# A change to a kernel

A Trainium2 kernel in Tile. Each change is traced through the code before it is run; then its result is given, and at the end why.

## The inputs

From the reference program:

~~~python
D_MODEL = 1024
BATCH = 1
SEQ = 1024
DEPTH = 1
CHUNK = 64
N_META = 16
Q_BLOCK = 128
SB_HEADS = 8
SB_HEAD_DIM = 64
SB_WIDTH = SB_HEADS * SB_HEAD_DIM
SB_SCALE = SB_HEAD_DIM ** -0.5
HG_HEADS = 4
HG_KEY_DIM = 128
HG_VAL_DIM = 128
HG_KEY_WIDTH = HG_HEADS * HG_KEY_DIM
HG_VAL_WIDTH = HG_HEADS * HG_VAL_DIM
HG_SCALE = HG_KEY_DIM ** -0.5
N_BRANCH = 2
SPLIT_SIZES = (SB_WIDTH, SB_WIDTH, SB_WIDTH, SB_WIDTH,
               HG_KEY_WIDTH, HG_KEY_WIDTH, HG_VAL_WIDTH, HG_VAL_WIDTH,
               D_MODEL, D_MODEL)
IN_COLS = sum(SPLIT_SIZES)
EPS = 1e-6
kernel_name = "hybrid_stickbreak_hgrn2_block"
_drawn_inputs = setup_inputs
def setup_inputs(seed: int = 0) -> dict:
    key = jax.random.key(seed)
    ks = jax.random.split(key, 10)
    f32 = jnp.float32
    x = jax.random.normal(ks[0], (BATCH, SEQ, D_MODEL), f32)
    meta = jax.random.normal(ks[1], (N_META, D_MODEL), f32)
    norm_g = 1.0 + 0.02 * jax.random.normal(ks[2], (DEPTH, D_MODEL), f32)
    w_in = jax.random.normal(ks[3], (DEPTH, D_MODEL, IN_COLS), f32) * D_MODEL ** -0.5
    w_sb_out = jax.random.normal(ks[4], (DEPTH, SB_WIDTH, D_MODEL), f32) * SB_WIDTH ** -0.5
    w_hg_out = jax.random.normal(ks[5], (DEPTH, HG_VAL_WIDTH, D_MODEL), f32) * HG_VAL_WIDTH ** -0.5
    w_out = jax.random.normal(ks[6], (DEPTH, D_MODEL, D_MODEL), f32) * D_MODEL ** -0.5
    hg_norm_g = 1.0 + 0.02 * jax.random.normal(ks[7], (DEPTH, HG_VAL_WIDTH), f32)
    hg_lb_logits = 0.1 * jax.random.normal(ks[8], (DEPTH + 1, HG_KEY_WIDTH), f32)
    final_norm_g = 1.0 + 0.02 * jax.random.normal(ks[9], (D_MODEL,), f32)
    return {"x": x, "meta": meta, "norm_g": norm_g, "w_in": w_in, "w_sb_out": w_sb_out,
            "w_hg_out": w_hg_out, "w_out": w_out, "hg_norm_g": hg_norm_g,
            "hg_lb_logits": hg_lb_logits, "final_norm_g": final_norm_g}
def setup_inputs(seed=0):
    import zlib
    import numpy as np
    out = dict(_drawn_inputs(seed))
    spreads = {}
    factors = {'meta': 4.542,
     'norm_g': 5.076,
     'hg_norm_g': 8.0,
     'hg_lb_logits': 8.0,
     'final_norm_g': 2.851}
    for name, (base, spread) in spreads.items():
        noise = np.random.default_rng([zlib.crc32(name.encode()), seed]).standard_normal(out[name].shape)
        drawn = base * np.exp(spread * noise) if base else spread * noise
        out[name] = __import__('jax').numpy.asarray(drawn.astype(out[name].dtype))
    for name, factor in factors.items():
        out[name] = (out[name] * factor).astype(out[name].dtype)
    return out
~~~

## The kernel

This version passes the check below. Parts that the changes do not touch are left out, as marked.

~~~python
from contextlib import ExitStack
import concourse.bass as bass
import concourse.tile as tile
from concourse import mybir
from concourse.masks import make_identity
from concourse._compat import with_exitstack
F32 = mybir.dt.float32
F32R = mybir.dt.float32r
U8 = mybir.dt.uint8
AF = mybir.ActivationFunctionType
ALU = mybir.AluOpType
PSUM = bass.MemoryType.PSUM
P = 128
D = 1024
NC = D // P
SEQ = 1024
NM = 16
L = SEQ + NM
NB = SEQ // P
EPS = 1e-6
LEAD_A = 4000.0
LEAD_B = 2000.0
FRONT = 0.6
HP = 200
SH = 2
SL = 2
CUT = 8
HT = 512
NSLOT = 7
SB_SCALE = 64 ** -0.5
HG_SCALE = 128 ** -0.5
C_Q, C_K, C_V, C_SG, C_HQ, C_HF, C_HI, C_HG, C_GS, C_GH = (
    0, 512, 1024, 1536, 2048, 2560, 3072, 3584, 4096, 5120)
REAL = [(NM, 512), (NM + 512, 512)]
FULL = [(0, 348), (348, 346), (694, 346)]
QUART = [(0, 256), (256, 256), (512, 256), (768, 272)]
N_GS = 6
WS = 456
FILL = (2, 1, 1, 2)
@with_exitstack
def block_kernel(ctx: ExitStack, tc: tile.TileContext, x, meta, norm_g, w_in, w_sb_out,
                 w_hg_out, w_out, hg_norm_g, hg_lb_logits, final_norm_g, out):
    nc = tc.nc
    V, S, G, T = nc.vector, nc.scalar, nc.gpsimd, nc.tensor
    base = ctx.enter_context(tc.tile_pool(name="sb", bufs=1))
    psum = ctx.enter_context(tc.tile_pool(name="ps", bufs=1, space=PSUM))
    dram = ctx.enter_context(tc.tile_pool(name="dr", bufs=1, space=bass.MemoryType.DRAM))
    uid = [0]
    def nm(s):
        uid[0] += 1
        return f"{s}_{uid[0]}"
    BUFS = {"wr": 2, "wh": 2, "wl": 2, "stk": 6, "q": 2, "ab": 4, "v": 4, "pt": 2, "wt": 2, "y": 4, "ve": 2,
            "s4": 5, "st": 3, "sg": 3, "xb": 9, "sq": 2,  "pw": NSLOT, "su": 2, "co": 2, "ch": 1, "x11": 1}
    PB = {"acc": 3, "z": 2, "tr": 2, "av": 1}
    HOME = ("ident", "mhalf", "lbl", "hgg", "s4", "uh", "ul", "wr", "wh", "wl", "sg", "ones", "lb", "lbd", "omlb")
    here = [base]
    def sb(tag, shape, dt=F32):
        p = base if tag in HOME else here[-1]
        return p.tile(shape, dt, tag=tag, name=nm(tag), bufs=BUFS.get(tag, 1))
    def ps(tag):
        return psum.tile([P, 512], F32, tag=tag, name=nm(tag), bufs=PB[tag])
    def kept(name, shape, dt=F32):
        return dram.tile(shape, dt, tag=name, name=nm(name))
    def phase(name):
        return tc.tile_pool(name=name, bufs=1, reuse_waits="tile")
    ident = sb("ident", [P, P])
# ... lines 67 to 69 left out
    S.activation(sb("s4", [P, 8]), mhalf, AF.Square)
    def rsqrt_mean(ss, n, width):
        r = sb("s4", [P, 8])
        G.tensor_scalar(r[:, :width], ss, 1.0 / n, EPS, op0=ALU.mult, op1=ALU.add)
        G.tensor_tensor(r[:, :width], r[:, :width], mhalf[:, :width], op=ALU.pow)
        return r
    half_rows = []
    def fetch_w(src, col, chunks):
        if chunks > NC // 2:
            raw = sb("wr", [P, NC, P])
        else:
            if not half_rows:
                t = sb("wl", [P, 2, NC // 2, P])
                half_rows.extend((t[:, 0], t[:, 1]))
            half_rows.reverse()
            raw = half_rows[0]
        nc.sync.dma_start(raw[:, :chunks], src[:, col:col + P].rearrange("(c p) n -> p c n", p=P))
        return raw
    def load_w(src, col, chunks, raw=None, tags=("wh", "wl"), eng=G):
        if raw is None:
            raw = fetch_w(src, col, chunks)
# ... lines 91 to 110 left out
    SUM = {}
# ... lines 112 to 122 left out
    FIRST = [C_HI + P * h for h in range(4)]
# ... lines 124 to 140 left out
    def stats(b):
        v = blk[b]
        rows, ss, r = v["rows"], sb("s4", [P, 8]), sb("s4", [P, 8])
        sq = sb("sq", [P, D + 1], mybir.dt.bfloat16)
        S.activation(sq[:rows], eps_x[b][:rows], AF.Square, scale=D ** -0.5, accum_out=ss[:rows, 0:1])
        v["ss"], v["r"] = ss, r
    def root(b):
        v = blk[b]
        rows, ss, r = v["rows"], v["ss"], v["r"]
        G.tensor_tensor(r[:rows, 0:1], ss[:rows, 0:1], mhalf[:rows, 0:1], op=ALU.pow)
    def scaled(b):
        v = blk[b]
        rows, xs = v["rows"], xbs[b]
        for cs in ((slice(0, 512), slice(512, D)) if b < 2 else (slice(0, D),)):
            V.scalar_tensor_tensor(xs[:rows, cs], xs[:rows, cs], v["r"][:rows, 0:1], gbc[:rows, cs],
                                   op0=ALU.mult, op1=ALU.mult)
    def turned(b, c4):
        v = blk[b]
        rows = v["rows"]
        tp = ps(("tr", "z")[b % 2]).rearrange("p (c n) -> p c n", c=4)
        for c in range(4):
            T.transpose(tp[:, c, :rows], xbs[b][:rows, (c4 * 4 + c) * P:(c4 * 4 + c + 1) * P], ident[:rows, :rows])
        v["tp", c4] = tp[:, :, :rows]
    def part_of(b, c4):
        v = blk[b]
        return slice(c4 * 4, c4 * 4 + 4), slice(v["t0"], v["t0"] + v["rows"])
    def high_part(b, c4):
        cs, tt = part_of(b, c4)
        S.activation(uh[:, cs, tt], blk[b]["tp", c4], AF.Copy)
    def low_part(b, c4):
        cs, tt = part_of(b, c4)
        V.tensor_tensor(ul[:, cs, tt], blk[b]["tp", c4], uh[:, cs, tt].bitcast(F32), op=ALU.subtract)
    def whole(b, c4):
        v = blk[b]
        v["x"] = xbs[b].rearrange("p (c n) -> p c n", c=NC)
        S.activation(v["x"][:, c4 * 4:c4 * 4 + 4, :v["rows"]], v["tp", c4], AF.Copy)
    FURTHER = {}
    def further(b):
        lo, hi = (NM if b == 0 else 0), blk[b + 4]["rows"]
# ... lines 180 to 183 left out
        V.tensor_tensor(x11, x12, x11, op=ALU.subtract)
        V.tensor_tensor(x12, x22, x12, op=ALU.subtract)
        V.tensor_tensor(x22, x22, x11, op=ALU.subtract)
        V.tensor_tensor(x21, x21, x22, op=ALU.subtract)
# ... lines 188 to 190 left out
    def group(src, col, chunks, pieces, operand, evac, begin=None, after=(), w=None, fetch=None):
        return dict(src=src, col=col, chunks=chunks, pieces=pieces, operand=operand, evac=evac, begin=begin,
                    after=list(after), w=w, fetch=fetch)
    def u_operand(c, t0, n):
        return uh[:, c, t0:t0 + n], ul[:, c, t0:t0 + n]
    def proj(col, pieces, evac, begin=None, after=()):
        return group(w_in[0], col, NC, pieces, u_operand, evac, begin, after)
    def ensure(g):
        if "quanta" not in g and g["w"] is None:
            if g["fetch"]:
                g["fetch"]()
            g["w"] = load_w(g["src"], g["col"], g["chunks"])
    def piece_quanta(g, t0, n, first):
# ... lines 204 to 206 left out
            def emit():
                if k0 == 0:
                    first()
                    box["acc"] = ps("acc")
                acc = box["acc"][:, :n]
                h, lo = g["w"]
                for k in range(k0, k1):
                    c, part = divmod(k, 3)
                    a = (h, h, lo)[part][:, c]
                    b = g["operand"](c, t0, n)[(0, 1, 0)[part]]
                    T.matmul(acc, a, b, start=(k == 0), stop=(k == total - 1))
                if k1 == total:
                    g["evac"](acc, t0, n)
            return (max(n, 256) * (k1 - k0) / 2.4, emit)
        return [quantum(k, k + 3) for k in range(0, total, 3)]
    def stream(groups, nxt=None):
        q, pend = [], []
        for i, g in enumerate(groups):
            if "quanta" in g:
                q, pend = q + pend + g["quanta"], []
                continue
            follow = groups[i + 1] if i + 1 < len(groups) else nxt
            def first(g=g, follow=follow, state=[]):
                if not state:
                    state.append(1)
                    ensure(g)
                    if g["begin"]:
                        g["begin"]()
                    if follow is not None:
                        ensure(follow)
            qs = []
            for t0, n in g["pieces"]:
                qs += piece_quanta(g, t0, n, first)
            late, pend = pend, g["after"]
            for k, x in enumerate(late):
                qs.insert(4 + 3 * k, x)
            q += qs
        return q + pend
    def emit_all(q):
        for _, fn in q:
            fn()
    fillq = []
    done = [0.0, 0.0]
    def interleave(steps, lead=0.0):
        for _, fill in steps:
            fillq.extend(fill)
        for main, fill in steps:
            base = done[1]
            done[1] += sum(w for w, _ in fill)
            total = sum(w for w, _ in main)
            span = done[1] - base
            m = 0.0
            for w, fn in main:
                fn()
                m += w
                target = base + span * m / total + lead
                while fillq and done[0] < target:
                    fw, ff = fillq.pop(0)
                    ff()
                    done[0] += fw
    def keep_raw(to):
        def ev(acc, t0, n):
            c = sb("sg", [P, 512])
            S.activation(c[:, :n], acc, AF.Copy)
            nc.scalar.dma_start(to[:, t0:t0 + n], c[:, :n])
        return ev
# ... lines 273 to 277 left out
    def high_w(i):
        raw = raws[i]
        h, lo = (w3[:, 0], w3[:, 1]) if i == 2 else (sb("wh", [P, NC, P], F32R), sb("wl", [P, NC, P], F32R))
        first_w[i] = h, lo
        for c in range(0, NC, SH):
            S.activation(h[:, c:c + SH], raw[:, c:c + SH], AF.Copy)
    def low_w(i, c):
        h, lo = first_w[i]
        cs = slice(c * SL, c * SL + SL)
        V.tensor_tensor(lo[:, cs], raws[i][:, cs], h[:, cs].bitcast(F32), op=ALU.subtract)
        if c == 3 and i == 0:
            raws.append(fetch_w(w_in[0], FIRST[2], NC))
    def piece(g, k):
        t0, n = QUART[k]
        acc = formed[g, k] = ps("acc")[:, :n]
        h, lo = first_w[g]
        for part in range(3):
            for c in range(NC):
                T.matmul(acc, (h, h, lo)[part][:, c], (uh, ul, uh)[part][:, c, t0:t0 + n], start=(part == c == 0),
                         stop=(part == 2 and c == NC - 1))
    def kept_piece(g, k):
        raw_out[g](formed[g, k], *QUART[k])
    def further_high(b, k):
        src, h, low, ts = FURTHER[b, k]
        V.tensor_copy(h[:, :, ts], src)
    def further_high_s(b, k):
        src, h, low, ts = FURTHER[b, k]
        formed["high"] = S.activation(h[:, :, ts], src, AF.Copy)
    def further_low(b, k):
        src, h, low, ts = FURTHER[b, k]
        formed["low"] = V.tensor_tensor(low[:, :, ts], src, h[:, :, ts].bitcast(F32), op=ALU.subtract)
    STEPS = dict(S=stats, r=root, D=scaled, T=turned, H=high_part, L=low_part, R=whole, w=high_w, v=low_w, P=piece, E=kept_piece, X=further,
                 Y=further_high, y=further_high_s, Z=further_low)
# ... lines 311 to 337 left out
    def out_q(p, hf, c):
        cs = slice(hf * HT, (hf + 1) * HT)
        h, lo = sb("ch", [P, HT], F32R), sb("cl", [P, HT], F32R)
        S.activation(h, c, AF.Copy, scale=SB_SCALE)
        V.scalar_tensor_tensor(lo, c, SB_SCALE, h.bitcast(F32), op0=ALU.mult, op1=ALU.subtract)
        nc.scalar.dma_start(kept_q[p][:, 0, cs], h.bitcast(F32))
        nc.scalar.dma_start(kept_q[p][:, 1, cs], lo.bitcast(F32))
    def out_silu(to, scale):
        def fn(p, hf, c):
            sg = sb("ch", [P, HT])
            S.activation(sg, c, AF.Sigmoid)
            V.scalar_tensor_tensor(c, c, scale, sg, op0=ALU.mult, op1=ALU.mult)
            nc.scalar.dma_start(to[p][:, hf * HT:(hf + 1) * HT], c)
        return fn
    def out_gate(gcol):
        def fn(p, hf, c):
            S.activation(c, c, AF.Sigmoid)
            nc.scalar.dma_start(gates[gcol, p][:, hf * HT:(hf + 1) * HT], c)
        return fn
# ... lines 357 to 361 left out
    def ured(c0, t0):
        return uh[:, c0:c0 + 4, t0:t0 + HT], ul[:, c0:c0 + 4, t0:t0 + HT]
    U11, U21, U22 = ured(0, NM), ured(4, NM), ured(4, NM + HT)
    ORDER = [("w11", U11), ("s2", SUM[2]), ("s1", SUM[1]), ("s3", SUM[3]), ("w12", U21), ("s4", U22), ("w22", SUM[4])]
# ... lines 366 to 396 left out
        _, p, fin = twins[i]
# ... lines 398 to 433 left out
    t = sb("wt", [P, 2, 2, 512], F32R)
    V.memset(t[:, :, :, 0:P].bitcast(F32), 0.0)
    wt_last = [t[:, k] for k in range(2)]
    t = sb("wt", [P, 2, 2, 512], F32R)
    wt_full = [t[:, k] for k in range(2)]
    n_full = [0]
    t = sb("wtm", [P, 2, 256], F32R)
    V.memset(t.bitcast(F32), 0.0)
    wt_meta = [t[:, k] for k in range(2)]
    t = sb("vm", [P, 2, 2, P], F32R)
# ... lines 444 to 449 left out
    def pair_groups(p):
        st = {}
        def bk():
            st["k"] = [sb("stk", [P, L], F32R) for _ in range(2)]
            st["y"] = sb("y", [P, SEQ])
            nc.sync.dma_start(st["y"], kept_sg[p])
        def bv():
            st["vt"] = sb("pt", [P, L + 1])
            st["dv"] = sb("pt", [P, L + 1])
            st["ve"] = sb("ve", [P, NB])
            V.memset(st["vt"][:, 0:1], 0.0)
        def ek(acc, t0, n):
            for hh in range(2):
                r0, r1 = hh * 64, 64 - hh * 64
                kst = st["k"][hh]
                src = acc[r0:r0 + 64]
                hi = kst[r0:r0 + 64, t0:t0 + n]
                S.activation(hi, src, AF.Copy)
                V.tensor_tensor(kst[r1:r1 + 64, t0:t0 + n], src, hi.bitcast(F32), op=ALU.subtract)
        def ev(acc, t0, n):
            vt = st["vt"]
            S.activation(vt[:, t0 + 1:t0 + n + 1], acc, AF.Copy)
            V.tensor_tensor(st["dv"][:, t0:t0 + n], vt[:, t0:t0 + n], acc, op=ALU.subtract)
            if t0 + n == L:
                G.tensor_copy(st["ve"], vt[:, NM + P:NM + P + (NB - 1) * P + 1:P])
        def v_blocks(b4):
            def emit():
                if b4 == 0:
                    st["v"] = [sb("v", [P, NB, P], F32R) for _ in range(2)]
                tp = ps("tr").rearrange("p (b n) -> p b n", b=4)
                for b in range(4):
                    t0 = NM + (b4 * 4 + b) * P
                    T.transpose(tp[:, b], st["dv"][:, t0:t0 + P], ident)
                for hh in range(2):
                    src = tp[:, :, hh * 64:hh * 64 + 64]
                    hi = st["v"][hh][:, b4 * 4:b4 * 4 + 4, 0:64]
                    S.activation(hi, src, AF.Copy)
                    V.tensor_tensor(st["v"][hh][:, b4 * 4:b4 * 4 + 4, 64:128], src, hi.bitcast(F32), op=ALU.subtract)
            return (440.0, emit)
        def v_meta_block():
            vm = v_meta[p % 2]
            st["vm"] = vm
            tp = ps("tr")
            T.transpose(tp[:NM, 0:P], st["dv"][:, 0:NM], ident)
            for r0 in (0, 32):
                src = tp[:NM, 0:P].rearrange("p (h n) -> p h n", h=2)
                S.activation(vm[r0:r0 + NM, :, 0:64], src, AF.Copy)
                V.tensor_tensor(vm[r0:r0 + NM, :, 64:128], src, vm[0:NM, :, 0:64].bitcast(F32), op=ALU.subtract)
        after_v = [v_blocks(0), v_blocks(1), (110.0, v_meta_block)]
        return st, [proj(C_V + P * p, FULL, ev, bv, after_v), proj(C_K + P * p, FULL, ek, bk)]
    def queries(i, hf):
        p, hh = divmod(i, 2)
        t = sb("q", [P, 2, HT], F32R)
        for r in range(2):
            nc.sync.dma_start(t[r * 64:r * 64 + 64].bitcast(F32), kept_q[p][hh * 64:hh * 64 + 64, :, hf * HT:(hf + 1) * HT])
        pairs[p][0]["q", hh, hf] = t
    class Unit:
        def __init__(self, st, hh, g, k):
            self.st, self.hh, self.g, self.k = st, hh, g, k
            self.w = [None, None]
# ... lines 510 to 514 left out
            def place(qi):
                if g > 1:
                    return sb("ab", [P, L])[:, :ns[qi]]
                if qi == 0:
                    room["t"] = sb("ab", [P, L])
                o = 0 if qi == 0 else ns[0]
                return room["t"][:, o:o + ns[qi]]
# ... lines 522 to 547 left out
        def values(self):
# ... lines 549 to 552 left out
            def meta_t():
                tp = ps("tr")
                for qi in range(2):
                    T.transpose(tp[:NM, qi * P:(qi + 1) * P], self.w[qi][:, 0:NM], ident)
                wm = wt_meta[k]
                with tc.high_priority(offset=HP):
                    S.activation(wm[0:NM], tp[:NM, :256], AF.Copy)
                    V.tensor_tensor(wm[32:32 + NM], tp[:NM, :256], wm[0:NM].bitcast(F32), op=ALU.subtract)
            def bank_t(gg):
                def emit():
                    tp = ps("tr")
                    if gg < g:
                        cols = [(j, qi, (j * 2 + qi) * P) for qi in range(2) for j in range(2)]
                        if st is pairs[3][0] and "full" not in st:
                            st["full"] = [sb("v", [P, 2, 512], F32R) for _ in range(2)]
                        wt, lo, where = st.get("full", wt_full)[n_full[0] % 2], 0, (0, 256)
                        n_full[0] += 1
                    else:
                        cols = [(0, 0, 2 * P), (1, 1, P), (0, 1, 3 * P)]
                        wt, lo, where = wt_last[k], P, (256, 0)
                    for j, qi, c in cols:
                        s0 = NM + (2 * gg + j) * P
                        T.transpose(tp[:, c:c + P], self.w[qi][:, s0:s0 + P], ident)
                    with tc.high_priority(offset=HP):
                        S.activation(wt[:, 0, lo:], tp[:, lo:], AF.Copy)
                        V.tensor_tensor(wt[:, 1, lo:], tp[:, lo:], wt[:, 0, lo:].bitcast(F32), op=ALU.subtract)
                    wts[gg] = (wt, where)
                return (440.0, emit)
            def bank_av(gg):
                def emit():
                    if gg == g:
                        self.av = ps("av")[:, :256]
                    wt, where = wts[gg]
                    for part in range(2):
                        for j in range(2):
                            T.matmul(self.av, st["v"][hh][:, 2 * gg + j], wt[:, part, where[j]:where[j] + 256],
                                     start=(gg == g and part == 0 and j == 0), stop=False)
                    if gg == 0:
                        T.matmul(self.av, st["vm"][:, hh], wt_meta[k], start=False, stop=True)
                        av = self.av
                        tmp = sb("sg", [P, 256])
                        S.activation(tmp[0:64], av[64:128], AF.Copy)
                        V.tensor_tensor(tmp[r0:r0 + 64], av[0:64], tmp[0:64], op=ALU.add)
                        for qi in range(2):
                            b = 2 * g + qi
                            y = st["y"][r0:r0 + 64, P * b:P * (b + 1)]
                            V.scalar_tensor_tensor(y, tmp[r0:r0 + 64, qi * P:(qi + 1) * P], st["ve"][r0:r0 + 64, b:b + 1], y,
                                                   op0=ALU.add, op1=ALU.mult)
                return (440.0 + 110.0 * (gg == 0), emit)
            q.append(bank_t(g))
            if g > 0:
                q.append(bank_t(g - 1))
            q.append((220.0, meta_t))
            for gg in range(g, -1, -1):
                q.append(bank_av(gg))
                if gg > 1:
                    q.append(bank_t(gg - 2))
            return q
    def zip_quanta(a, b):
        out, j = [], 0
        for i, x in enumerate(a):
            out.append(x)
            while j < len(b) and (j + 1) * len(a) * FRONT <= (i + 1) * len(b):
                out.append(b[j])
                j += 1
        return out + b[j:]
    lb = sb("lb", [P, 4])
    lbd = sb("lbd", [P, 4])
    omlb = sb("omlb", [P, 4])
    with tc.issue_after(formed["low"].ins):
        V.tensor_tensor(lbd, lbl[:, 0], lbl[:, 1], op=ALU.subtract)
    with tc.issue_after(formed["high"].ins):
        S.activation(lb, lbd, AF.Sigmoid)
        S.activation(omlb, lbd, AF.Sigmoid, scale=-1.0)
    masks, anchor = {}, []
    def make_mask(h):
        if h == 16:
# ... lines 630 to 638 left out
            for c in range(4):
                G.tensor_copy(d32[32 * c:32 * c + 32], ident[32 * c:32 * c + 32, 32 * c:32 * c + 32])
            masks["diagonal"] = d32
            o32 = sb("o32", [P, 32])
            G.memset(o32, 1.0)
            masks["ones"] = o32
            return
        m = P // (4 * h)
        m32 = sb("sg", [P, m, 3, h])
        G.memset(m32, 1.0)
        G.affine_select(out=m32, in_=m32, pattern=[[-4 * h, m], [-h, 3], [0, h]], compare_op=ALU.is_ge, fill=0.0,
                        base=0, channel_multiplier=1)
        G.affine_select(out=m32, in_=m32, pattern=[[4 * h, m], [h, 3], [0, h]], compare_op=ALU.is_ge, fill=0.0,
                        base=h - 1, channel_multiplier=-1)
        m8 = sb(f"mask{h}", [P, m // 4, 3 * h], U8)
        for c in range(4):
            G.tensor_copy(m8[32 * c:32 * c + 32],
                          m32[32 * c:32 * c + 32, c * m // 4:(c + 1) * m // 4].rearrange("p m j h -> p m (j h)"))
        masks[h] = m8
    MASKS = (1, 4, 16)
    def mask_after(h):
        with tc.issue_after(anchor[-1].ins):
            make_mask(h)
    def head_groups(hd):
        st = {}
        def bf():
            st["f"], st["k"] = sb("stk", [P, L]), sb("stk", [P, L])
            st["it"] = sb("pt", [P, L])
            nc.sync.dma_start(st["it"], kept_i[hd])
            st["qe"] = sb("wt", [P, 2, SEQ])
            st["q"] = st["qe"][:, 0]
            nc.sync.dma_start(st["q"], kept_hq[hd])
        def ef(acc, t0, n):
            f, kk = st["f"][:, t0:t0 + n], st["k"][:, t0:t0 + n]
            S.activation(kk, acc, AF.Sigmoid, scale=-1.0)
            S.activation(f, acc, AF.Sigmoid)
            G.tensor_scalar(f, f, omlb[:, hd:hd + 1], lb[:, hd:hd + 1], op0=ALU.mult, op1=ALU.add)
            G.tensor_scalar(kk, kk, omlb[:, hd:hd + 1], None, op0=ALU.mult)
        def i_blocks(b4):
            def emit():
                if b4 == 0:
                    st["i"] = sb("v", [P, NB, P])
                tp = ps("tr").rearrange("p (b n) -> p b n", b=4)
                for b in range(4):
                    t0 = NM + (b4 * 4 + b) * P
                    T.transpose(tp[:, b], st["it"][:, t0:t0 + P], ident)
                S.activation(st["i"][:, b4 * 4:b4 * 4 + 4], tp, AF.Copy)
            return (440.0, emit)
        def i_meta():
            st["im"] = st["it"][:, NM:NM + P]
            tp = ps("tr")
            T.transpose(tp[:NM, 0:P], st["it"][:, 0:NM], ident)
            V.tensor_copy(st["im"][:NM], tp[:NM, 0:P])
        after = [i_blocks(0), i_blocks(1), (110.0, i_meta)]
        if hd == 0:
            st["late"], after = after, []
        if hd >= len(kept_f):
            return st, [proj(C_HF + P * hd, FULL, ef, bf, after)]
        def kept_gates():
            bf()
            nc.sync.dma_start(st["f"], kept_f[hd])
            for t0 in range(0, L, L // 2):
                ef(st["f"][:, t0:t0 + L // 2], t0, L // 2)
        return st, [dict(quanta=[(0.0, kept_gates)] + after)]
    def recurrence(hd, st, ytag):
        q = []
        v = {"off": 0, "fo": 0}
        def keys_of(bb, c, n):
            return st["k"][:, NM + bb * P + c:NM + bb * P + c + n]
        def diagonal():
            v["at"], v["dg"] = sb("ab", [P, NB, P]), sb("dg", [P, NB, 32])
            at, dg = v["at"], v["dg"]
            V.tensor_tensor(at, st["k"][:, NM:].rearrange("p (b n) -> p b n", b=NB),
                            st["q"].rearrange("p (b n) -> p b n", b=NB), op=ALU.mult)
            V.tensor_tensor(st["q"], st["q"], st["f"][:, NM:], op=ALU.mult)
            v["cur"], v["fl"] = st["f"], sb("ab", [P, L])
            extend(1)
        def factors(h):
            o = v["off"] + (NM // h if h <= 16 else 0)
            return v["cur"][:, o:o + SEQ // h]
        def extend(h):
            m = SEQ // (4 * h)
            f4 = factors(h).rearrange("p (m j) -> p m j", j=4)
            q4, e4 = (st["qe"][:, k].rearrange("p (m j h) -> p m j h", j=4, h=h) for k in range(2))
            V.tensor_tensor(e4[:, :, 2:4, :], q4[:, :, 2:4, :], f4[:, :, 1:3].unsqueeze(3).to_broadcast([P, m, 2, h]),
                            op=ALU.mult)
            V.tensor_tensor(e4[:, :, 1, :], e4[:, :, 3, :], f4[:, :, 1:2].to_broadcast([P, m, h]), op=ALU.mult)
        def quads(h):
            def emit():
                m = 32 // (4 * h)
                if h == 1:
                    z = ps("z")[:, :256].rearrange("p (b n) -> p b n", b=NB)
                    for c in range(0, P, 32):
                        T.matmul(z[c:c + 32], masks["ones"], v["at"][:, :, c:c + 32], start=True, stop=True)
                    zd = z
                z = ps("z")[:, :384].rearrange("p (b k m n) -> p b k m n", b=NB, k=2, m=m)
                for bb in range(NB):
                    for c in range(0, P, 32):
                        rhs = st["qe"][:, :, bb * P + c:bb * P + c + 32].rearrange("p k (m n) -> p k m n", m=m)[:, :, :, h:]
                        T.matmul(z[c:c + 32, bb], keys_of(bb, c, 32), rhs, start=True, stop=True)
                update(h)
                update(2 * h)
                if h < 4:
                    extend(4 * h)
                if h == 1:
                    V.tensor_tensor(v["dg"], zd, masks["diagonal"].unsqueeze(1).to_broadcast([P, NB, 32]), op=ALU.mult)
                    G.memset(v["at"], 0.0)
                dst = v["dg"].rearrange("p b (m n) -> p b m n", m=m)
                mask = masks[h].unsqueeze(1)
                for d, k, lo, n in ((1, 0, 0, 3), (2, 1, 1, 2), (3, 1, 0, 1)):
                    V.copy_predicated(dst[:, :, :, d * h:], mask[:, :, :, :n * h].to_broadcast([P, NB, m, n * h]),
                                      z[:, :, k, :, lo * h:(lo + n) * h])
            return ({1: 6000.0, 4: 4500.0}[h], emit)
        def sixteens():
            z = ps("z")[:, :128].rearrange("p (b n) -> p b n", b=NB)
            for bb in range(NB):
                for c in range(0, P, 32):
                    T.matmul(z[c:c + 32, bb], keys_of(bb, c, 32), st["q"][:, bb * P + c + 16:bb * P + c + 32],
                             start=True, stop=True)
            update(16)
            V.copy_predicated(v["dg"][:, :, 16:], masks[16].unsqueeze(1).to_broadcast([P, NB, 16]), z)
            for c in range(0, P, 32):
                S.activation(v["at"][c:c + 32, :, c:c + 32], v["dg"][c:c + 32], AF.Copy)
        def halves(h):
            def emit():
                z = ps("z")[:, :NB // 2 * h].rearrange("p (b n) -> p b n", b=NB // 2)
                for bb in range(NB):
                    for c in range(0, P, 2 * h):
                        o = c + bb % 2 * h
                        T.matmul(z[o:o + h, bb // 2], keys_of(bb, c, h), st["q"][:, bb * P + c + h:bb * P + c + 2 * h],
                                 start=True, stop=True)
                update(h)
                at = v["at"].rearrange("p (b two) n -> p b two n", two=2)
                for c in range(0, P, 2 * h):
                    for odd in range(2):
                        o = c + odd * h
                        S.activation(at[c:c + h, :, odd, c + h:c + 2 * h], z[o:o + h], AF.Copy)
            return (1600.0, emit)
        def update(h):
# ... lines 778 to 781 left out
            else:
                ks, nk, fs, skip = kk[:, NM:L], SEQ // (2 * h), factors(h), 0
            fs = fs.rearrange("p (m two) -> p m two", two=2)
            kv = ks.rearrange("p (m two h) -> p m two h", two=2, h=h)[:, :, 0, :]
            V.tensor_tensor(kv, kv, fs[:, :, 1:2].to_broadcast([P, nk, h]), op=ALU.mult)
            nq = SEQ // (2 * h)
            qv = qt.rearrange("p (m two h) -> p m two h", two=2, h=h)[:, :, 1, :]
            V.tensor_tensor(qv, qv, fs[:, skip:, 0:1].to_broadcast([P, nq, h]), op=ALU.mult)
            nx = v["fl"][:, v["fo"]:v["fo"] + nk]
            V.tensor_tensor(nx, fs[:, :, 0], fs[:, :, 1], op=ALU.mult)
            v["cur"], v["off"] = v["fl"], v["fo"]
            v["fo"] += nk
        q += [(2500.0, diagonal), quads(1), quads(4), (2600.0, sixteens), halves(32), halves(64)]
        def keys(b4):
            def emit():
                if b4 == 0:
                    v["kt"] = sb("v", [P, NB, P])
                tp = ps("tr").rearrange("p (b n) -> p b n", b=4)
                for b in range(4):
                    bb = b4 * 4 + b - 1
                    if bb < 0:
                        T.transpose(tp[:NM, b], st["k"][:, 0:NM], ident)
                    else:
                        T.transpose(tp[:, b], st["k"][:, NM + bb * P:NM + (bb + 1) * P], ident)
                if b4 == 0:
                    V.tensor_copy(v["kt"][:NM, 7], tp[:NM, 0])
                    S.activation(v["kt"][:, 0:3], tp[:, 1:4], AF.Copy)
                else:
                    S.activation(v["kt"][:, 3:7], tp, AF.Copy)
            return (440.0, emit)
        def states(b4):
            def emit():
                if b4 == 0:
                    v["s"] = sb("stk", [P, NB, P])
                d = ps("av").rearrange("p (b n) -> p b n", b=4)
                for b in range(4):
                    bb = b4 * 4 + b - 1
                    if bb < 0:
                        T.matmul(d[:, b], v["kt"][:NM, 7], st["im"][:NM], start=True, stop=True)
                    else:
                        T.matmul(d[:, b], v["kt"][:, bb], st["i"][:, bb], start=True, stop=True)
                s = v["s"]
                for b in range(4):
                    bb = b4 * 4 + b
                    if bb == 0:
                        V.tensor_copy(s[:, 0], d[:, 0])
                    else:
                        fc = v["fl"][:, v["off"] + bb - 1:v["off"] + bb]
                        V.scalar_tensor_tensor(s[:, bb], s[:, bb - 1], fc, d[:, b], op0=ALU.mult, op1=ALU.add)
            return (900.0 if b4 else 200.0, emit)
        def outputs(b4):
            def emit():
                if b4 == 0:
                    v["o"] = sb("ab", [P, NB, P])
                    v["ss"] = sb("s4", [P, 8])
                z = ps("z").rearrange("p (b n) -> p b n", b=4)
                with tc.manual_schedule(engines={mybir.EngineType.PE}):
                    for b in range(4):
                        bb = b4 * 4 + b
                        T.matmul(z[:, b], v["at"][:, bb], st["i"][:, bb], start=True, stop=False)
                        T.matmul(z[:, b], st["q"][:, bb * P:(bb + 1) * P], v["s"][:, bb], start=False, stop=True)
                o = v["o"][:, b4 * 4:b4 * 4 + 4]
                V.tensor_copy(o, z)
                for b in range(4):
                    bb = b4 * 4 + b
                    sq = sb("sg", [P, P])
                    S.activation(sq, v["o"][:, bb], AF.Square, accum_out=v["ss"][:, bb:bb + 1])
                if b4 == 1:
                    r = rsqrt_mean(v["ss"], P, 8)
                    V.tensor_tensor(v["o"], v["o"], r.unsqueeze(2).to_broadcast([P, NB, P]), op=ALU.mult)
            return (1000.0, emit)
        q += [keys(0), keys(1), states(0), states(1), outputs(0), outputs(1)]
        def tail(b4):
            def emit():
                if b4 == 0:
                    v["y"] = sb(ytag, [P, SEQ])
                    yhg.append(v["y"])
                tp = ps("tr")
                for b in range(4):
                    T.transpose(tp[:, b * P:(b + 1) * P], v["o"][:, b4 * 4 + b], ident)
                S.activation(v["y"][:, b4 * 512:(b4 + 1) * 512], tp, AF.Copy, scale=hgg[:, hd:hd + 1])
            return (440.0, emit)
        return q, [tail(0), tail(1)]
    def gate_group(gcol, e):
        def eg(acc, t0, n):
            sg = sb("sg", [P, 512])
            S.activation(sg, acc, AF.Sigmoid)
            nc.scalar.dma_start(gates[gcol, e][:, t0 - NM:t0 - NM + n], sg)
        return proj(gcol + P * e, REAL, eg)
    def branch_group(e, w, ys, gcol, finish, begin=None):
        box = {}
        def fetch():
            if e % 2 and gcol == C_GS:
                g = sb("q", [P, SEQ])
                nc.sync.dma_start(g, gates[gcol, e])
                box["g"] = [g[:, :512], g[:, 512:]]
            else:
                box["g"] = [sb("sg", [P, 512]) for _ in range(2)]
                for hf in range(2):
                    nc.sync.dma_start(box["g"][hf], gates[gcol, e][:, hf * 512:(hf + 1) * 512])
        def operand(c, t0, n):
            return ys[c][0][:, t0:t0 + n], ys[c][1][:, t0:t0 + n]
        def ev(acc, t0, n):
            finish(acc, box["g"][t0 // 512], slice(t0, t0 + n))
        return group(w[0], P * e, 4, [(0, 512), (512, 512)], operand, ev, begin, fetch=fetch)
    def two(tags):
        if len(tags) == 1:
            t = sb(tags[0], [P, 2, SEQ], F32R)
            return [t[:, 0], t[:, 1]]
        return [sb(t, [P, SEQ], F32R) for t in tags]
    def split(y, tags):
        d = two(tags)
        S.activation(d[0], y, AF.Copy)
        V.tensor_tensor(d[1], y, d[0].bitcast(F32), op=ALU.subtract)
        return d
    yhg = []
    pairs = [pair_groups(p) for p in range(4)]
    heads = [head_groups(h) for h in range(4)]
    TM = [("y", "y", "pt", "pt"), ("ab", "ab", "stk", "stk")]
    M = [[None, None] for _ in range(4)]
    ysplit = []
    def merged(e, t):
        return M[t][e // 4][:, e % 4]
    def sb_groups(e):
        def begin():
            if e % 4 == 0:
                for t in range(4):
                    M[t][e // 4] = sb(TM[e // 4][t], [P, 4, 2 * P])
        def finish(acc, sg, cs):
            for t in range(cs.start // 256, cs.stop // 256):
                w = slice(256 * t - cs.start, 256 * t - cs.start + 256)
                V.tensor_tensor(merged(e, t), acc[:, w], sg[:, w], op=ALU.mult)
        return branch_group(e, w_sb_out, ysplit, C_GS, finish, begin)
    def split_all():
        for p, t in enumerate((("stk", "stk"), ("wt",), ("y", "stk"), ("y", "v"))):
            ysplit.append(split(pairs[p][0]["y"], t))
    sbg = [sb_groups(e) for e in range(8)]
    units = []
    for p in range(4):
# ... lines 921 to 923 left out
    def both(us, what):
        parts = [getattr(u, what)() for u in us]
        if what == "values" and len(parts) == 2:
            a, b = parts
            return a[:1] + b[:1] + a[1:3] + b[1:2] + a[3:] + b[2:]
        return [x for part in parts for x in part]
    def ahead(i):
        if i % 3 != 1 and i < len(units):
            queries(i // 3, 1 if i % 3 == 0 else 0)
    queries(0, 1)
    emit_all(stream(pairs[0][1], pairs[1][1][0]))
    late_q = stream(pairs[1][1][:1], pairs[1][1][1])
    emit_all(late_q[:CUT])
    emit_all(zip_quanta(late_q[CUT:], both(units[0], "scores")))
    rest = [gate_group(C_GS, e) for e in range(N_GS, 8)] + [gate_group(C_GH, e) for e in range(8)]
    share = FILL
    side, k0 = [], 0
    for p in range(4):
        own = ([pairs[1][1][1]], pairs[2][1], pairs[3][1], heads[0][1])[p]
        some = rest[k0:k0 + share[p]]
        k0 += share[p]
        side.append(own[:1] + some[1:2] + own[1:] + some[:1] + some[2:])
    rest = rest[k0:]
    steps = []
    for p in range(4):
        main = []
        for i in range(6 * p, 6 * p + 6):
            main.append((0.0, lambda i=i: ahead(i + 2)))
            nxt = both(units[i + 1], "scores") if i + 1 < len(units) else []
            main += zip_quanta(both(units[i], "values"), nxt)
            if 7 <= i < 7 + len(MASKS):
                main.append((0.0, lambda h=MASKS[i - 7]: mask_after(h)))
        steps.append((main, stream(side[p], side[p + 1][0] if p < 3 else heads[1][1][0])))
    main0, tail0 = recurrence(0, heads[0][0], "q")
    main0[3:3] = heads[0][0]["late"]
    for at, quantum in zip((-1,), main0):
        steps[3][0].insert(at, quantum)
    main0 = main0[1:]
    interleave(steps, LEAD_A)
    def hg_gate(h):
        def emit():
            y = yhg[h]
            g = sb("q", [P, SEQ])
            nc.sync.dma_start(g, kept_hg[h])
            V.tensor_tensor(y, y, g, op=ALU.mult)
        return (0.0, emit)
    tail = []
    for h in range(4):
        main, t = recurrence(h, heads[h][0], (None, "ab", "v", "ab")[h]) if h else (main0, tail0)
        main = main[:2] + tail + main[2:]
        tail = t + [hg_gate(h)]
        n = (0, 1, 2, 1)[h]
        some, rest = rest[:n], rest[n:]
        if h < 3:
            fill = stream(heads[h + 1][1] + some, heads[h + 2][1][0] if h < 2 else (rest + sbg)[0])
        else:
            fill = stream(some, sbg[0]) + [(0.0, split_all)] + stream(sbg[:2], sbg[2])
        interleave([(main, fill)], LEAD_B)
    while fillq:
        fillq.pop(0)[1]()
    emit_all(stream(sbg[2:4], sbg[4]) + tail)
    BH, BL = sb("uh", [P, 4, 4, HT], F32R), sb("ul", [P, 4, 4, HT], F32R)
    def out_rows(c):
        rows = []
        for k in range(2):
            r = sb("wr", [P, D])
            nc.sync.dma_start(r, w_out[0, (c + 4 * k) * P:(c + 4 * k + 1) * P, :])
            rows += [r[:, 0:HT], r[:, HT:D]]
        return rows
    def put(i, h, lo, src):
        S.activation(h, src, AF.Copy)
        V.tensor_tensor(lo, src, h.bitcast(F32), op=ALU.subtract)
    def direct(c):
        w11, w12, w21, w22 = orows.pop(0)
        for i, w in enumerate((w11, w21, w22)):
            put(i, BH[:, i, c], BL[:, i, c], w)
        V.tensor_tensor(w12, w12, w11, op=ALU.subtract)
        put(3, BH[:, 3, c], BL[:, 3, c], w12)
    WT = {}
    def by_two(tags):
        if len(tags) == 1:
            t = sb(tags[0], [P, 4, HT], F32R)
            return [t[:, c] for c in range(4)]
        if len(tags) == 3:
            t = sb(tags[0], [P, 2, HT], F32R)
            return [t[:, 0], t[:, 1]] + [sb(t, [P, HT], F32R) for t in tags[1:]]
        ts = [sb(t, [P, 2, HT], F32R) for t in tags]
        return [ts[c // 2][:, c % 2] for c in range(4)]
    def summed(c):
        if c == 0:
            for k, (hi, lo) in {2: (("wt",), ("stk", "stk")), 3: (("y", "y"), ("stk", "ab")),
                                4: (("wl", "wtm", "vm"), ("q", "q"))}.items():
                WT[k] = (by_two(hi), by_two(lo))
        w11, w12, w21, w22 = orows.pop(0)
        V.tensor_tensor(w11, w12, w11, op=ALU.subtract)
        V.tensor_tensor(w12, w22, w12, op=ALU.subtract)
        V.tensor_tensor(w22, w22, w11, op=ALU.subtract)
        V.tensor_tensor(w21, w21, w22, op=ALU.subtract)
        for k, w in ((2, w22), (3, w12), (4, w21)):
            put(k, WT[k][0][c], WT[k][1][c], w)
    ysplit2 = []
    orows = [out_rows(0)]
    for e in range(4, 8):
        direct(e - 4)
        orows.append(out_rows((e + 1) % 4))
        if e == 6:
            for p, t in enumerate((("wt",), ("stk", "v"), ("v", "ab"), ("v", "v"))):
                ysplit2.append(split(yhg[p], t))
        if e < 7:
            emit_all(stream([sbg[e]], sbg[e + 1]))
    def hg_groups(e):
        def finish(acc, sg, cs):
            V.tensor_tensor(sg, acc, sg, op=ALU.mult)
            for t in range(cs.start // 256, cs.stop // 256):
                w = slice(256 * t - cs.start, 256 * t - cs.start + 256)
                V.tensor_tensor(merged(e, t), merged(e, t), sg[:, w], op=ALU.add)
        return branch_group(e, w_hg_out, ysplit2, C_GH, finish)
    hgs = [hg_groups(e) for e in range(8)]
    emit_all(stream(sbg[7:], hgs[0]))
    for e in range(8):
        if e % 2 == 0:
            summed(e // 2)
            if e < 6:
                orows.append(out_rows(e // 2 + 1))
        emit_all(stream([hgs[e]], hgs[e + 1] if e < 7 else None))
    fgb = sb("stk", [P, D])
    nc.scalar.dma_start(fgb, final_norm_g.partition_broadcast(P))
    us = [sb("sg", [P, HT]) for _ in range(3)]
    sums = [sb(t, [P, 2, 4, P]) for t in ("wh", "wh")]
    pws = [sb("v", [P, 2, 4, P], F32R) for _ in range(4)]
    t = sb("wt", [P, 2, 2, 4, P], F32R)
    pws += [t[:, i] for i in range(2)]
    def wb(i):
        return [BH[:, i, c] for c in range(4)], [BL[:, i, c] for c in range(4)]
    OUT = [("w11", wb(0)), ("s2", WT[2]), ("s1", wb(3)), ("s3", WT[3]), ("w12", wb(1)), ("s4", wb(2)), ("w22", WT[4])]
    XT = [("wr", "wr"), ("ab", "y"), ("wr", "wr"), ("ab", "y")]
    blocks = [dict() for _ in range(4)]
    POOLED = (3, 5)
    def prep_out(k):
        i, j = divmod(k, 7)
        d = blocks[i]
        if j == 0:
            a11, a21 = (M[i][0][:, :, n * P:(n + 1) * P] for n in range(2))
            a12, a22 = (M[i][1][:, :, n * P:(n + 1) * P] for n in range(2))
            d.update(w11=a11, w12=a12, w22=a22, s1=sums[0][:, 0], s2=sums[0][:, 1], s3=sums[1][:, 0], s4=sums[1][:, 1])
            d["x"] = [sb(t, [P, D]) for t in XT[i]]
            d["ss"] = [sb("s4", [P, 8]) for _ in range(2)]
            for n in range(2):
                b = 2 * i + n
                nc.sync.dma_start(d["x"][n], x[0, b * P:(b + 1) * P, :])
        if j == 1:
            V.tensor_tensor(d["s1"], a21_of(i), d["w22"], op=ALU.add)
            V.tensor_tensor(d["s2"], d["s1"], d["w11"], op=ALU.subtract)
            V.tensor_tensor(d["s3"], d["w11"], a21_of(i), op=ALU.subtract)
            V.tensor_tensor(d["s4"], d["w12"], d["s2"], op=ALU.subtract)
        src, t = d[OUT[j][0]], pws[k % len(pws)]
        S.activation(t[:, 0], src, AF.Copy)
        (V, G)[j in POOLED].tensor_tensor(t[:, 1], src, t[:, 0].bitcast(F32), op=ALU.subtract)
    def a21_of(i):
        return M[i][0][:, :, P:2 * P]
    def partial(d, n, a, b=None):
        ss = d["ss"][n]
        if b is None:
            G.tensor_scalar(ss[:, 3:4], ss[:, a:a + 1], EPS, None, op0=ALU.add)
        else:
            G.tensor_scalar(ss[:, 3:4], ss[:, a:a + 1], ss[:, b:b + 1], EPS, op0=ALU.add, op1=ALU.add)
    def root(d, n, last):
        ss = d["ss"][n]
        G.tensor_scalar(ss[:, 4:5], ss[:, last:last + 1], ss[:, 3:4], None, op0=ALU.add)
        G.tensor_tensor(ss[:, 5:6], ss[:, 4:5], mhalf[:, 0:1], op=ALU.pow)
    def ready(i, n):
        xb, ss = blocks[i]["x"][n], blocks[i]["ss"][n]
        b = 2 * i + n
        for hf, cs in enumerate((slice(0, 512), slice(512, 1024))):
            V.scalar_tensor_tensor(xb[:, cs], xb[:, cs], ss[:, 5:6], fgb[:, cs], op0=ALU.mult, op1=ALU.mult)
            (nc.sync, nc.scalar)[hf].dma_start(out[0, b * P:(b + 1) * P, cs], xb[:, cs])
    def closing(d):
        b, r = NB - 1, d["ss"][1][:, 5:6]
        for hf in range(2):
            S.activation(d["f1"][hf], d["f1"][hf], AF.Copy, scale=d["ss"][0][:, 5:6])
            nc.sync.dma_start(out[0, (b - 1) * P:b * P, hf * HT:(hf + 1) * HT], d["f1"][hf])
        V.tensor_scalar(us[0], us[0], r, None, op0=ALU.mult)
        S.activation(us[1], us[1], AF.Copy, scale=r)
        nc.sync.dma_start(out[0, b * P:, HT:], us[0])
        nc.scalar.dma_start(out[0, b * P:, :HT], us[1])
    def product_out(k):
        i, j = divmod(k, 7)
        d = blocks[i]
        key, (bh, bl) = OUT[j]
        t = pws[k % len(pws)]
        acc = ps(("acc", "z", "tr", "acc", "z", "tr", "acc")[j])
        accs = [acc] if k < 27 else [acc[:, :HT // 2], ps("z")[:, :HT // 2]]
        for n, a in enumerate(accs):
            for c in range(4):
                for part in range(3):
# ... lines 1119 to 1123 left out
        lo, hi = slice(0, HT), slice(HT, D)
        def add(dst, src, eng=V):
            eng.tensor_tensor(dst, src, dst, op=ALU.add)
        def square(n, w, col):
            S.activation(ps("av")[:, :w.stop - w.start], d["x"][n][:, w], AF.Square, scale=D ** -0.5,
                         accum_out=d["ss"][n][:, col:col + 1])
# ... lines 1130 to 1186 left out
_INS = ["x", "meta", "norm_g", "w_in", "w_sb_out", "w_hg_out", "w_out", "hg_norm_g", "hg_lb_logits", "final_norm_g"]
def kernel(**inputs):
# ... lines 1189 to 1193 left out
    for name in _INS:
        a = _np.ascontiguousarray(inputs[name])
        arrays[f"in_{name}"] = a
        args.append(nc.dram_tensor(f"in_{name}", a.shape, mybir.dt.from_np(a.dtype), kind="ExternalInput").ap())
    o = nc.dram_tensor("out_0", (1, SEQ, D), F32, kind="ExternalOutput").ap()
# ... lines 1199 to 1203 left out
~~~

## The check

Each version is built for the chip and then run in the instruction-level simulator with its race detector on. The run must end, and the outputs must be finite and agree with the reference within bounds. A version can fail by a data race, a semaphore race, a deadlock, NaN or inf, wrong values, a read of memory that it has not written, or a refusal by the build. The simulator fills memory that was never written with NaN and refuses most reads of bytes that still belong to an earlier tile. Tile gives a tile its slot at its first write; tiles of one tag take their slots in the order in which the code first writes them, while other ready work may be reordered; a deadlock over slots is found when the kernel is built.

## Change 1, to the kernel above

~~~diff
--- before.py
+++ after.py
@@ -894,6 +894,11 @@
         S.activation(d[0], y, AF.Copy)
         V.tensor_tensor(d[1], y, d[0].bitcast(F32), op=ALU.subtract)
         return d
+    def split_here(y, h):
+        lo = y.bitcast(F32R)
+        S.activation(h, y, AF.Copy)
+        V.tensor_tensor(lo, y, h.bitcast(F32), op=ALU.subtract)
+        return [h, lo]
     yhg = []
     pairs = [pair_groups(p) for p in range(4)]
     heads = [head_groups(h) for h in range(4)]
@@ -981,7 +986,8 @@
         interleave([(main, fill)], LEAD_B)
     while fillq:
         fillq.pop(0)[1]()
-    emit_all(stream(sbg[2:4], sbg[4]) + tail)
+    late = stream(sbg[2:4], sbg[4])
+    emit_all(late[:len(late) // 2] + tail + late[len(late) // 2:])
     BH, BL = sb("uh", [P, 4, 4, HT], F32R), sb("ul", [P, 4, 4, HT], F32R)
     def out_rows(c):
         rows = []
@@ -1011,8 +1017,8 @@
         return [ts[c // 2][:, c % 2] for c in range(4)]
     def summed(c):
         if c == 0:
-            for k, (hi, lo) in {2: (("wt",), ("stk", "stk")), 3: (("y", "y"), ("stk", "ab")),
-                                4: (("wl", "wtm", "vm"), ("q", "q"))}.items():
+            for k, (hi, lo) in {2: (("wt",), ("stk", "stk")), 3: (("y", "y"), ("stk", "stk")),
+                                4: (("wl", "wtm", "vm"), ("q", "v"))}.items():
                 WT[k] = (by_two(hi), by_two(lo))
         w11, w12, w21, w22 = orows.pop(0)
         V.tensor_tensor(w11, w12, w11, op=ALU.subtract)
@@ -1026,9 +1032,11 @@
     for e in range(4, 8):
         direct(e - 4)
         orows.append(out_rows((e + 1) % 4))
-        if e == 6:
-            for p, t in enumerate((("wt",), ("stk", "v"), ("v", "ab"), ("v", "v"))):
-                ysplit2.append(split(yhg[p], t))
+        if e == 4:
+            highs = two(("wt",))
+            ysplit2 += [split_here(yhg[p], highs[p]) for p in range(2)]
+        if e in (5, 6):
+            ysplit2.append(split_here(yhg[e - 3], sb("v", [P, SEQ], F32R)))
         if e < 7:
             emit_all(stream([sbg[e]], sbg[e + 1]))
     def hg_groups(e):
@@ -1046,7 +1054,7 @@
             if e < 6:
                 orows.append(out_rows(e // 2 + 1))
         emit_all(stream([hgs[e]], hgs[e + 1] if e < 7 else None))
-    fgb = sb("stk", [P, D])
+    fgb = sb("ab", [P, D])
     nc.scalar.dma_start(fgb, final_norm_g.partition_broadcast(P))
     us = [sb("sg", [P, HT]) for _ in range(3)]
     sums = [sb(t, [P, 2, 4, P]) for t in ("wh", "wh")]
~~~

### Trace

1. The hunks in order.
   - `split_here(y, h)` is new: high part into `h`, low part written over `y` through `y.bitcast(F32R)`.
   - The `sbg[2:4]` stream is cut in half and `tail` goes between the halves.
   - `summed`: `WT[3]` low goes from ("stk","ab") to ("stk","stk"); `WT[4]` low goes from ("q","q") to ("q","v").
   - The splits of `yhg` move to e = 4, 5, 6: one "wt" tile and two "v" tiles for the highs, with the lows left in the `yhg` tiles.
   - `fgb` moves from "stk" to "ab".

2. `split_here`: is writing over the source safe? S reads `y` to make `h`. V then reads `y` and `h` and writes `lo`, which covers the same bytes element for element at the same dtype width. The ScalarE read comes before the VectorE write on the same tile, so the tracked WAR dependency orders them. Both operands are in SBUF, all partitions start at 0, and `h` and `lo` are F32R views like those that `split` gave. `operand` slices `ys[c][0][:, t0:t0 + n]` and `ys[c][1]`, both [P, SEQ]. The list order is p = 0, 1 at e = 4, p = 2 at e = 5 and p = 3 at e = 6, so the indices match. This hunk is sound; its cost is that all four `yhg` tiles now live until the last `hgs` matmul.

3. Where the `yhg` tiles live: `recurrence(0, ..., "q")`, then `(None, "ab", "v", "ab")`. So "q" holds one, "ab" two and "v" one, until `hgs[7]`.

4. The cut stream. A branch group has 2 pieces, each with 12 matmuls in quanta of 3, hence 4 quanta per piece and 8 per group. `late` has 16 quanta, so the cut falls between `sbg[2]` and `sbg[3]`. In the first quantum of `sbg[2]`, `ensure(follow)` fetches `sbg[3]`, whose e is odd: `g = sb("q", [P, SEQ])`. The tail then asks for `hg_gate(3)`'s `g = sb("q", ...)`. With `yhg[0]` in one of the two slots, that DMA must wait until `sbg[3]`'s evacuation has read its gate, and that evacuation is written later in the code. Is this a cycle? The matmuls of `sbg[3]`, its "acc" bank and its `finish` use nothing of `yhg[3]` or of the gate tile. They are other ready work and may go ahead of the waiting DMA. No cycle follows from it.

5. "q" afterwards: `sbg[5]` comes after `hg_gate(3)`, then `sbg[7]`, then `WT[4]` low's first tile. Each previous holder is read out before the next needs the slot: `sbg[7]` is streamed in full before `summed(0)`. One free slot serves them all.

6. "stk", 6 slots. `split_all` gives ("stk","stk"), one in ("y","stk") and none in the others, so 3, read until `sbg[7]`. `M[2][1]` and `M[3][1]` take 2 at e = 4. At `summed(0)` the three `ysplit` tiles are finished with, so 4 slots are free, and `WT[2]` and `WT[3]` take exactly 4. `fgb` would have been a seventh; it has left the tag.

7. "ab", 4 slots. `yhg[1]`, `yhg[3]`, `M[0][1]` and `M[1][1]` fill it from e = 4. After `hgs[7]` the two `yhg` tiles are released. `fgb` takes one slot and block 1's `x[0]` the other. Block 3's `x[0]` takes the slot of `M[0][1]`, finished with after block 0. This tag fits.

8. "wt", 2 slots. At e = 4 `ysplit[1]` holds one and `highs` gets the other, after head 3's `qe`. `WT[2]` high takes `ysplit`'s slot at `summed(0)`. The late `sb("wt", [P, 2, 2, 4, P])` takes that of `highs` after `hgs[7]`.

9. "v", 4 slots, up to `hgs[7]`. `yhg[2]` (now a low part), `ysplit[3]`'s low, and the highs of `yhg[2]` and `yhg[3]` make four. `by_two(("q", "v"))` makes two [P, 2, HT] tiles, and `ts[c // 2]` puts c = 2, 3 into the "v" one. Its first write is `put(4)` in `summed(2)`, at e = 4 of the `hgs` loop. `ysplit[3]` is released after `sbg[7]`, so the slot is there. Four live tiles: `yhg[2]`, two highs, `WT[4]` low.

10. "v" after `hgs[7]`. The unchanged line is `pws = [sb("v", [P, 2, 4, P], F32R) for _ in range(4)]`. Three slots come back: `yhg[2]` and the two highs. `WT[4]` low does not, because `OUT` has `("w22", WT[4])` at j = 6, which is used at k = 6, 13, 20 and 27. So the need is 4 + 1 = 5 tiles against `"v": 4`. In the old code `WT[4]` low was wholly in "q" and the four "v" tiles were all split results, finished with at this point, so 4 of 4 fitted.

11. Can the fifth wait for a release? `prep_out(0)`, `(1)` and `(2)` write `pws[0..2]` and take the three slots. `prep_out(3)` writes `pws[3]` for the first time and needs a fourth.
    - With `len(pws)` = 6, the same tile objects serve again: `pws[0]` at k = 0, 6, 12, 18, 24; `pws[1]` at 1, 7, 13, 19, 25; `pws[2]` at 2, 8, 14, 20, 26. None is released before its last use.
    - `product_out(3)` needs `pws[3]`, and its accumulator is "acc" (j = 3).
    - Tiles of "acc" are first written in code order, so the products at j = 0, 3, 6 after k = 3 stand behind it: k = 6 and 24 for `pws[0]`, k = 7 and 13 for `pws[1]`, k = 14 and 20 for `pws[2]`, k = 6, 13, 20 and 27 for `WT[4]`.
    - Each possible release therefore waits for `product_out(3)`, which waits for `prep_out(3)`, which waits for a release.

    Reordering ready work does not break this circle, since every member of it is a slot or data dependency. Lines 1119 to 1123, which hold the matmul operands, and the loop in 1130 to 1186 are left out; the tuple `bh, bl` and the test `k < 27` show that both halves of each `OUT` entry are passed in and that k runs to at least 27.

12. Forecast. The new in-place lows, the cut stream and the "q", "stk", "ab" and "wt" counts close. The move of `WT[4]` low's second tile to "v" does not: it stays live through the closing products while `pws` wants all four "v" slots. That holds on every schedule and shows when slots are assigned, before any data is computed. A deadlock over slots, found at the build, is expected.

Verdict before the run: it deadlocks (chance of passing: 4 in 100).

### Result

The version deadlocked.

~~~text
DeadlockException: Deadlock detected!
Tile wr_1287_8664 (needed by I-8668, InstDMACopy from kernel.py::1081) is waiting for a slot of tag 'wr' of pool 'sb' (bufs=2); all of that tag's slots are held by wr_1266_8463, wr_1267_8464.
Tile v_1264_8461 (needed by I-8479, InstActivation from kernel.py::1088) is waiting for a slot of tag 'v' of pool 'rest' (bufs=4); all of that tag's slots are held by v_1211_8072, v_1261_8458, v_1262_8459, v_1263_8460.
Tile y_1303_8814 (needed by I-8818, InstDMACopy from kernel.py::1081) is waiting for a slot of tag 'y' of pool 'rest' (bufs=4); all of that tag's slots are held by y_1116_7497, y_1203_8064, y_1204_8065, y_1273_8520.
Tile z_1294_8718 (needed by I-8719, InstMatmult from kernel.py::1127) is waiting for a slot of tag 'z' of pool 'ps' (bufs=2); all of that tag's slots are held by z_1279_8569, z_1286_8645.
If the tiles on a line above must be live at the same time, raise bufs= for their tag or give some of them another tag.
  line 1207, in kernel: with tile.TileContext(nc) as tc:
~~~

## Trying a fix

Steps 10 and 11 found it. `v_1264` is `pws[3]`; `v_1211` is the second low tile of `WT[4]`, and `v_1261` to `v_1263` are `pws[0..2]`, filling bufs=4. `pws[3]` needs another home: "q", where `yhg[0]` ends with `hgs[7]`.

~~~diff
--- before.py
+++ after.py
@@ -1059,5 +1059,5 @@
     us = [sb("sg", [P, HT]) for _ in range(3)]
     sums = [sb(t, [P, 2, 4, P]) for t in ("wh", "wh")]
-    pws = [sb("v", [P, 2, 4, P], F32R) for _ in range(4)]
+    pws = [sb(t, [P, 2, 4, P], F32R) for t in ("v", "v", "v", "q")]
     t = sb("wt", [P, 2, 2, 4, P], F32R)
     pws += [t[:, i] for i in range(2)]
~~~

"v" then holds the `WT[4]` low tile and three `pws` tiles, "q" the other low tile and `pws[3]`. The tile is 4 KiB per partition like the [P, SEQ] ones of "q", so no pool grows. The "wr", "z" and "y" waits in the message should dissolve as consequences. Likely the left-out closing lines ask nothing of "q", which both `WT[4]` lows filled before. What remains is an unseen race or wrong value in the in-place split. Chance of passing: 88 in 100.

The patched version was refused by the build.

~~~text
DOES NOT COMPILE: [INTERNAL_ERROR] [NCC_INLA001] Unhandled exception with message: === BIR verification failed ===
Reason: Instruction output is consumed by FP32r matmult I-8099 but is not rounded to FP32r
Instruction: I-6462
Opcode: Activation
Instruction Source: (Activation: I-6462)Source Kernel "kernel:"File "kernel.py",line 862
Output index: 0
Argument AP:
Access Pattern: [[1024,128],[1,512]]
Offset: 0
Memory Location: {q_992_6456}@SB<0,136960>(128x4096)#Internal DebugInfo: <q_992_6456||[128, 1024]>
[cut]
~~~

### A second try, on top of the first

The deadlock is gone; the first try's cause held. The build now refuses a fault it hid. I-6462, line 862, writes [[1024,128],[1,512]] of `q_992_6456`, which is `yhg[0]`: the F32 ACTIVATE of `tail`. The verifier ties it to FP32r matmul I-8099, because `lo = y.bitcast(F32R)` hands that tile to the matmuls; the later subtract, though it covers all its bytes, does not satisfy it. The message is cut. Rounding `y` itself would lose the low part, so all four lows need own tiles. `split` gives them, over freed slots: head 0 in "wt", head 1 in "v"; head 3 takes "q" and `yhg[1]`'s "ab"; head 2 then takes `yhg[3]`'s "ab" and the "v" of `ysplit[3]`. Keys keep the order.

~~~diff
--- before.py
+++ after.py
@@ -895,9 +895,4 @@
         V.tensor_tensor(d[1], y, d[0].bitcast(F32), op=ALU.subtract)
         return d
-    def split_here(y, h):
-        lo = y.bitcast(F32R)
-        S.activation(h, y, AF.Copy)
-        V.tensor_tensor(lo, y, h.bitcast(F32), op=ALU.subtract)
-        return [h, lo]
     yhg = []
     pairs = [pair_groups(p) for p in range(4)]
@@ -1028,14 +1023,11 @@
         for k, w in ((2, w22), (3, w12), (4, w21)):
             put(k, WT[k][0][c], WT[k][1][c], w)
-    ysplit2 = []
+    ysplit2 = {}
     orows = [out_rows(0)]
     for e in range(4, 8):
         direct(e - 4)
         orows.append(out_rows((e + 1) % 4))
-        if e == 4:
-            highs = two(("wt",))
-            ysplit2 += [split_here(yhg[p], highs[p]) for p in range(2)]
-        if e in (5, 6):
-            ysplit2.append(split_here(yhg[e - 3], sb("v", [P, SEQ], F32R)))
+        for p, t in {4: ((0, ("wt",)), (1, ("v", "v"))), 5: ((3, ("q", "ab")),), 6: ((2, ("ab", "v")),)}.get(e, ()):
+            ysplit2[p] = split(yhg[p], t)
         if e < 7:
             emit_all(stream([sbg[e]], sbg[e + 1]))
~~~

No matmul operand shares a tile with an unrounded `yhg` write any more. During `hgs`, "v" holds three split tiles and one of `WT[4]`, "ab" two splits and two of `M`, "q" one split and one of `WT[4]`; "stk" is unchanged. After `hgs[7]` three "v", one "q" and two "ab" slots come back, enough for `pws`, `fgb` and `x`. The tight spot is head 2's low, which waits for `sbg[7]`; nothing printed there waits on it. Chance of passing: 83 in 100.

The patched version passed the check.

The run shows that the patched version is built and passes; it was not run on a chip. Both faults are cured. The lows in place are given up, and head 3 is split before head 2. "nothing printed there waits on it" holds of `sbg[7]` alone: after it the `hgs` matmuls at c = 2 read head 2's low, and `WT[4]`'s second "v" tile comes behind it. The first try's reading of the left-out closing lines was a guess. Its "What remains is an unseen race or wrong value in the in-place split" was false: what remained was an output not rounded for an FP32r matmul, which the build refused. The cut stream was not tested alone.

## Why change 1 failed

A tile keeps its slot until its last use, so a tag needs room for all tiles live at once; this follows from the code's `bufs` and the stated check. The old kernel was protected by `WT[4]` low lying wholly in "q".

The second fault has its own rule: the build refuses an instruction output that it takes to be consumed by an FP32r matmul and that is not rounded to FP32r. The build's verifier states it and names an ACTIVATE whose bytes a rounded subtract later overwrites. Not every plain F32 write into such a tile is refused: the kernel that passes zeroes `wt_meta`, which `bank_av` gives to a matmul, with `V.memset(t.bitcast(F32), 0.0)`. Its complaint thus appears to go by the memory location, not by the last write alone; that is inferred from this one refusal. `split_here` put the plain F32 writes of `yhg` and the F32R low part into one tile. The old `split` protected these lines: its high and low parts had F32R tiles of their own, so no matmul read the tile that `tail` and `hg_gate` wrote. The first try cured the slot shortage, but not this refusal.

On a chip. The build stops while the instructions are being ordered, so no program exists and nothing reaches a chip.

The trace in hindsight. The forecast of a deadlock was right, and by the right cause. Steps 10 and 11 decided it, and they hold.

Step 2 proved false in "This hunk is sound": it checked the order of the accesses and the dtype width, not the earlier writers of the tile. Step 12 repeated the slip when it counted the in-place lows among what closes. The deadlock hid this second fault until the first try was built.

Recounted: 16 quanta with the cut at 8, `pws[0]` at k = 0, 6, 12, 18, 24, and three "v" slots freed after `hgs[7]`.

The deadlock message lists no "q", "stk", "ab" or "wt" tile, which fits steps 5 to 8. Values from `split_here` were never computed, and the patched version no longer holds it. Step 11's account of products rested partly on left-out lines, as step 11 said.

To carry over. When a long-lived tile is moved to another tag, add up every later user of that tag, unchanged lines included, over the whole life of the tile, and check which reused tiles give a slot back before the next first write. When a matmul is to read a tile as F32R, look also at what wrote that tile earlier, not only at the last write.
